# A change to a kernel

A Trainium2 kernel in Tile. Each change is traced through the code before it is run; then its result is given, and at the end why.

## The inputs

From the reference program:

~~~python
D_MODEL = 1024
BATCH = 1
SEQ = 1024
DEPTH = 4
DEC_BATCH = 8
DEC_SEQ = 4
PAST_LEN = 4096
PAGE_SIZE = 128
N_MIXERS = 3
N_LAYERS_A = (DEPTH + 2) // 3
N_LAYERS_B = (DEPTH + 1) // 3
N_LAYERS_C = DEPTH // 3
D_CONV = D_MODEL
CONV_A_WIDTH = 3
N_HEADS = 16
HEAD_DIM = D_MODEL // N_HEADS
N_KV = 2
HPG = N_HEADS // N_KV
D_ATT = N_HEADS * HEAD_DIM
CMP_BLOCK = 32
SLC_BLOCK = 64
CMP_PER_SLC = SLC_BLOCK // CMP_BLOCK
TOP_N = 16
N_LOCAL = 2
WINDOW = 512
Q_BLOCK = 32
NEG_INF = -1e30
FORCE = 1e9
D_RNN = D_MODEL
N_RG_BLOCKS = 4
RG_BLOCK = D_RNN // N_RG_BLOCKS
CONV_C_WIDTH = 4
RG_C = 8.0
ALPHA = (2 * DEPTH) ** 0.25
BETA = (8 * DEPTH) ** -0.25
LN_EPS = 1e-5
kernel_name = 'hybrid_conv_nsa_rglru_deepnorm_step'
~~~

The reference program's inputs, by name, type and shape:

~~~text
x_prompt: float32 [1, 1024, 1024]
x_sample: float32 [8, 4, 1024]
cache_nsa_kv: float32 [1, 320, 128, 4, 2, 64]
cache_nsa_win: float32 [1, 8, 512, 2, 2, 64]
state_conv_a: float32 [2, 8, 2, 1024]
state_lru_h: float32 [1, 8, 1024]
state_lru_conv: float32 [1, 8, 3, 1024]
page_table: int32 [8, 32]
ln_g: float32 [4, 1024]
ln_b: float32 [4, 1024]
a_w_in: float32 [2, 1024, 4096]
a_conv_w: float32 [2, 3, 1024]
a_w_out: float32 [2, 1024, 1024]
b_w_in: float32 [1, 1024, 2864]
b_w_cmp: float32 [1, 2, 32, 2, 64]
b_w_out: float32 [1, 1024, 1024]
c_w_in: float32 [1, 1024, 2048]
c_conv_w: float32 [1, 4, 1024]
c_conv_b: float32 [1, 1024]
c_w_a: float32 [1, 4, 256, 256]
c_b_a: float32 [1, 1024]
c_w_x: float32 [1, 4, 256, 256]
c_b_x: float32 [1, 1024]
c_lam: float32 [1, 1024]
c_w_out: float32 [1, 1024, 1024]
~~~

## The kernel

This version passes the check below. Parts that the changes do not touch are left out, as marked.

~~~python
from contextlib import ExitStack
import numpy as np
import concourse.bass as bass
import concourse.tile as tile
from concourse import mybir
F32 = mybir.dt.float32
F32R = mybir.dt.float32r
I32 = mybir.dt.int32
AF = mybir.ActivationFunctionType
ALU = mybir.AluOpType
AX = mybir.AxisListType
PSUM = bass.MemoryType.PSUM
DRAM = bass.MemoryType.DRAM
P = 128
D = 1024
NCH = 8
TP = 1024
TS = 32
T = TP + TS
TC = 352
# ... lines 21 to 24 left out
BIG = 1e33
LNW = 2112
def shape_constants():
    f = np.float32
    p = np.arange(P)[:, None]
    out = {}
    a = np.arange(1024)[None] - 896
    posm = np.where(a <= p, a - p, -BIG).astype(f)
    w = np.arange(640)[None] - 512
# ... lines 34 to 40 stand in the diff
    r = np.arange(P)
    s, g, t, h = r // 64, r // 32 % 2, r // 8 % 4, r % 8
    slope = (f(2.0) ** (f(-8.0) * (np.arange(1, 17).astype(f)) / f(16))).astype(f)
    srow = slope[g * 8 + h][:, None]
    n = np.arange(128)[None]
    tt = t[:, None]
    out["srow"] = srow
    out["cb"] = (srow * (PAST + tt - (32 * n + 31)).astype(f)).astype(f)
# ... lines 49 to 53 left out
    for pr in range(4):
        kb, kt = np.arange(TS) // 4, np.arange(TS) % 4
# ... lines 56 to 63 left out
    for pr in range(4):
# ... lines 65 to 68 left out
    cols, at = {}, 0
# ... lines 70 to 72 left out
    return np.ascontiguousarray(np.concatenate(list(out.values()), 1).astype(f)), cols
CST, COLS = shape_constants()
SLOPES = (np.float32(2.0) ** (np.float32(-8.0) * (np.arange(1, 17).astype(np.float32)) / np.float32(16))).astype(np.float32)
R_G, R_B, R_CA, R_CC, R_CB, R_BA, R_BX, R_LAM, R_SA, R_SC, R_H = 0, 4, 8, 14, 18, 19, 20, 21, 22, 54, 78
NROWS = 86
class Trunk:
    def __init__(self, ctx, tc, io):
        self.ctx, self.tc, self.nc, self.io = ctx, tc, tc.nc, io
    def pool(self, name, bufs, stack=None, **kw):
        return (stack or self.ctx).enter_context(self.tc.tile_pool(name=name, bufs=bufs, **kw))
# ... lines 83 to 91 stand in the diff
        from concourse.masks import make_identity
        make_identity(nc, self.idf)
        self.ones_m = self.cp.tile([P, P], F32, name="ones_m")
# ... lines 95 to 107 stand in the diff
        return self.ws.tile([P, w], dt, name="ws", tag="ws")
    def ct(self, w=512, dt=F32):
        return self.cc.tile([P, w], dt, name="c", tag="c")
    def cst(self, name, dst):
        a, b = COLS[name]
        self.nc.sync.dma_start(dst, self.io["cst"][:, a:b])
    def params(self, pm):
        nc, io = self.nc, self.io
        self.PT = self.cp.tile([P, NCH, NROWS], F32, name="PT")
        st = self.wsl()
# ... lines 118 to 127 left out
            ps = pm.tile([P, 4, P], F32, name="aux", tag="aux")
# ... lines 129 to 132 left out
    def par(self, c, r):
        return self.PT[:, c, r:r + 1]
    def split(self, hi, lo, src, eng_hi="act", eng_lo="dve"):
        nc = self.nc
        if eng_hi == "act":
            nc.scalar.copy(hi, src)
        else:
            nc.vector.tensor_copy(hi, src)
        e = nc.vector if eng_lo == "dve" else nc.gpsimd
        e.tensor_sub(lo, src, hi.bitcast(F32))
    def get_w(self, key, fn):
        if key not in self.pre:
            self.pre[key] = fn()
        return self.pre.pop(key)
# ... lines 147 to 167 stand in the diff
        return pm.tile([P, 512], F32, name="mm", tag="mm")
    def aux(self, pm, dt=F32):
        return pm.tile([P, 512], dt, name="aux", tag="aux")
    def load_x(self, pm):
        nc, io = self.nc, self.io
        X = [self.view2(self.xt()) for _ in range(NCH)]
        toks = [(i * P, P) for i in range(8)] + [(TP, TS)]
        tiles = []
        for i, (t0, n) in enumerate(toks):
# ... lines 177 to 183 left out
        for grp in (toks[0:3], toks[3:6], toks[6:9]):
# ... lines 185 to 191 left out
    def out_phase(self, pm, wsrc, U, X, ln, lp, res=None, spill=None, final=None, nxt=()):
# ... lines 193 to 198 left out
        W = {}
        order = [(c, j) for c in range(5) for j in range(3)] + [(c, j) for j in range(3) for c in (5, 6, 7)]
        PIECES = ((0, 0), (P, 0), (224, 32))
        def norm(j):
# ... lines 203 to 220 left out
            for q, v in ((0, rs), (1, nb)):
                bp = self.aux(pm)
# ... lines 223 to 230 left out
            for c in range(NCH):
                d = self.ct(TC)
                xh, xl = X[c][:, 0, sl], X[c][:, 1, sl]
                nc.gpsimd.tensor_add(d, xh.bitcast(F32), xl.bitcast(F32))
                nc.vector.tensor_mul(d, d, RB[0])
                nc.vector.tensor_add(d, d, RB[1])
                nc.scalar.activation(d, d, AF.Identity, bias=self.par(c, R_B + ln), scale=self.par(c, R_G + ln))
                if spill is not None:
                    nc.sync.dma_start(spill[c][:, sl], d)
                if final is not None:
# ... lines 241 to 246 stand in the diff
                if c == NCH - 1:
                    self.fetch(nxt)
            sl = slice(j * TC, (j + 1) * TC)
            ps = self.mm(pm)[:, 0:TC]
            self.dense(ps, W[c], U, j)
            y = self.ct(TC)
            xh, xl = X[c][:, 0, sl], X[c][:, 1, sl]
            x = self.ct(TC)
            if res is None:
                nc.gpsimd.tensor_add(x, xh.bitcast(F32), xl.bitcast(F32))
# ... lines 257 to 286 left out
    def layer_a(self, pm, a, X, lp, side=None):
        nc, io = self.nc, self.io
        stt = nc.vector.scalar_tensor_tensor
        win = io["a_w_in"][a]
# ... lines 291 to 345 left out
        win = self.io["a_w_in"][a]
# ... lines 347 to 351 left out
        x, n, r, e, f, c, m, acc = (t[:, i] for i in range(8))
        ts = nc.vector.tensor_scalar
        tt = nc.vector.tensor_tensor
        stt = nc.vector.scalar_tensor_tensor
        ts(out=m, in0=lam, scalar1=-1.0, scalar2=0.0, op0=ALU.mult, op1=ALU.max)
        stt(out=x, in0=lam, scalar=-1.0, in1=lam, op0=ALU.mult, op1=ALU.max)
        ts(out=x, in0=x, scalar1=87.0, scalar2=0.0, op0=ALU.min, op1=ALU.add)
        magic = 12582912.0
        ts(out=n, in0=x, scalar1=1.4426950408889634, scalar2=magic, op0=ALU.mult, op1=ALU.add)
        ts(out=n, in0=n, scalar1=-magic, scalar2=0.0, op0=ALU.add, op1=ALU.add)
        stt(out=r, in0=n, scalar=-0.693359375, in1=x, op0=ALU.mult, op1=ALU.add)
        stt(out=r, in0=n, scalar=2.12194440e-4, in1=r, op0=ALU.mult, op1=ALU.add)
        ts(out=e, in0=r, scalar1=1.0 / 40320, scalar2=-1.0 / 5040, op0=ALU.mult, op1=ALU.add)
# ... lines 365 to 372 left out
        ts(out=f, in0=e, scalar1=2.0, scalar2=0.0, op0=ALU.add, op1=ALU.add)
# ... lines 374 to 376 left out
        ts(out=acc, in0=c, scalar1=1.0 / 17, scalar2=1.0 / 15, op0=ALU.mult, op1=ALU.add)
# ... lines 378 to 381 left out
        ts(out=m, in0=m, scalar1=2.0, scalar2=0.0, op0=ALU.mult, op1=ALU.add)
# ... lines 383 to 385 left out
        ts(out=hb[:, 0], in0=self.PT[:, :, R_BA], scalar1=0.5, scalar2=0.0, op0=ALU.mult, op1=ALU.add)
        ts(out=hb[:, 1], in0=self.PT[:, :, R_BX], scalar1=0.5, scalar2=0.0, op0=ALU.mult, op1=ALU.add)
        return sp, hb
    def layer_c(self, pm, X, lp):
        nc, io = self.nc, self.io
        stt = nc.vector.scalar_tensor_tensor
        win = io["c_w_in"][0]
# ... lines 393 to 494 left out
        prev = None
# ... lines 496 to 506 left out
        win = self.io["c_w_in"][0]
        return [(("c", c), lambda c=c: self.load_w(win[:, c * P:(c + 1) * P])) for c in (0, 1)]
    def make_final(self, pm):
        nc, io = self.nc, self.io
        yp = io["o_y_prompt"][0]
        ys = io["o_y_sample"].rearrange("b t f -> (b t) f")
        state = {}
# ... lines 514 to 533 left out
        nc, io = self.nc, self.io
# ... lines 535 to 537 left out
        src = io["page_table"].rearrange("b p -> p b")
# ... lines 539 to 550 left out
    def compress_part(self, b0):
        nc, io = self.nc, self.io
        acc = self.wsl(1024).rearrange("p (b f) -> p b f", b=4)
        for jg in range(8):
# ... lines 555 to 558 left out
            for b in range(b0, b0 + 4):
                G = self.big()[:, 0:2048]
# ... lines 561 to 573 left out
                yield
        nc.sync.dma_start(self.kcd[:, b0:b0 + 4], acc)
    def kv_weights(self, half, k2):
        nc = self.nc
        c0, nw = D + 384 * half, 384 + 48 * half
        pool, tag = (self.wp, "w") if k2 < 3 else (self.bp, "big")
        w = pool.tile([P, LNW], F32R, name=tag, tag=tag)[:, 0:4 * nw].rearrange("p (a k f) -> p a k f", a=2, k=2)
        st = self.wsl(2 * nw).rearrange("p (k f) -> p k f", k=2)
        nc.sync.dma_start(st, self.io["b_w_in"][0][k2 * 256:(k2 + 1) * 256, c0:c0 + nw].rearrange("(k p) f -> p k f", p=P))
        self.split(w[:, 0], w[:, 1], st, "act", "dve")
# ... lines 584 to 608 stand in the diff
        win_p = io["o_nsa_win_prompt"][0, 0].rearrange("t c g d -> t (c g d)")
        win_s = io["o_nsa_win_sample"][0].rearrange("b t c g d -> b t (c g d)")
        nc.sync.dma_start(win_s[:, 0:508, :], io["cache_nsa_win"][0].rearrange("b t c g d -> b t (c g d)")[:, 4:512, :])
# ... lines 612 to 623 stand in the diff
            if half == 0:
                pc = self.aux(pm)[0:32, 0:256]
            for g4 in range(3):
                tts = range(4 * g4, min(4 * g4 + 4, 9))
                kn = []
                for tt in tts:
                    t0 = tt * P if tt < 8 else T - P
                    ps = self.mm(pm)[:, 0:nw]
                    n = 0
                    for k in range(NCH):
                        xh, xl = X[k][:, 0, t0:t0 + P], X[k][:, 1, t0:t0 + P]
# ... lines 635 to 639 left out
                    kv = self.ct(nw)
# ... lines 641 to 676 left out
                br = half
# ... lines 678 to 681 left out
                if g4 < 2:
                    put_k(br, ps, off + g4 * 512, 512)
                else:
                    self.split(KN[:, br, 0], KN[:, br, 1], ps[:, 96:128], "act", "dve")
            if half == 0:
                kc = self.ct(256)
                nc.vector.tensor_copy(kc[0:32], pc)
                v = kc[0:32, P:256].rearrange("p (g d) -> p g d", g=2)
                self.split(VC[:, :, 0:64], VC[:, :, 64:128], v, "dve", "dve")
# ... lines 691 to 725 stand in the diff
            kh, kl = ks[s]
# ... lines 727 to 738 stand in the diff
        self.cst("sel", sel)
        gm = bs.tile([32, 48], F32, name="gm")
        nc.vector.tensor_copy(gm, B["GS"][96:128])
        GR = bs.tile([P, 4, 3], F32, name="GR")
        ps = self.aux(pm)
        for pr in range(4):
            nc.tensor.matmul(ps[:, pr * 48:(pr + 1) * 48], sel[0:32, pr * P:(pr + 1) * P], gm, start=True, stop=True)
        gt = self.ct(192)
        gt4 = gt.rearrange("p (r b h) -> p r b h", r=4, b=3)
        for pr in range(4):
# ... lines 749 to 756 stand in the diff
            for h in range(16):
                g, hh, r0 = h // 8, h % 8, 64 * (h % 2)
                src = q2[r0:r0 + 64, a, h // 2].rearrange("p (r s t) -> p r s t", r=4, s=2)
                for s in range(2):
                    dst = QB[64 * g:64 * g + 64, a].rearrange("p (r s) m -> p r s m", s=2)[:, :, s]
                    dst = dst[:, :, 64 * s + 32 * g + hh:64 * s + 32 * g + 32:8]
                    eng = nc.vector.tensor_copy if h % 2 else nc.scalar.copy
                    eng(dst, src[:, :, s])
            yield
# ... lines 766 to 770 left out
        PC, DM = pcd[:, 0], pcd[:, 1]
        st = bs.tile([P, 4, 24], F32, name="dst")
        for pr in range(4):
# ... lines 774 to 778 left out
            kk = self.ct(512, F32R).rearrange("p (a n) -> p a n", a=2)
# ... lines 780 to 782 left out
            pcm, t = PC[:, pr], st[:, pr]
# ... lines 784 to 789 left out
            nc.tensor.matmul(ps[:, 0:P], gs, pcm, start=True, stop=True)
            sc = self.ct(512)
            nc.vector.tensor_reduce(out=sc[:, 0:64], in_=ps[:, 0:P].rearrange("p (n q) -> p n q", q=2), axis=AX.X, op=ALU.add)
            nc.vector.memset(sc[:, 0:1], 1e9)
            nc.vector.memset(sc[:, 63:65], 1e9)
            nc.vector.max(out=t[:, 8:16], in_=sc[:, 0:65])
            nc.vector.match_replace(out=sc[:, 128:193], in_to_replace=t[:, 8:16], in_values=sc[:, 0:65], imm_value=-1.0)
            nc.vector.max(out=t[:, 16:24], in_=sc[:, 128:193])
            nc.vector.match_replace(out=sc[:, 256:321], in_to_replace=t[:, 16:24], in_values=sc[:, 128:193], imm_value=-1.0)
# ... lines 799 to 808 stand in the diff
        st = bs.tile([P, 32], F32, name="st", tag="st", bufs=2)
        SN = bs.tile([P, 96], F32, name="SN", tag="SN", bufs=2)
        ntm = SN[:, 64:96]
        a = COLS["ntm"][0] + 32 * pr
        nc.sync.dma_start(ntm, io["cst"][:, a:a + 32])
        def keys(srcs):
            k = self.wp.tile([P, LNW], F32R, name="w", tag="w")[:, 0:2048].rearrange("p (s a n) -> p s a n", s=2, a=2)
            for s in range(2):
                tp = self.aux(pm)
# ... lines 818 to 821 left out
        S = [self.xt(F32)[:, 0:2048].rearrange("p (g f) -> p g f", g=4) for _ in range(2)]
        for br in range(2):
# ... lines 824 to 831 left out
        ks = keys([[wr[:, s, i, 0:P] for i in range(4)] for s in range(2)])
        wb = self.ct(512)
        self.cst("wb", wb)
        ps = self.mm(pm)
        self.scores(ps, QB, ks, pr, 512)
        SW = self.ct(512)
# ... lines 838 to 847 left out
                nc.gpsimd.tensor_scalar(bj[:, i], Dc["DM"][:, pr], -float(4 * jg + i), Dc["srow"], op0=ALU.add, op1=ALU.mult)
# ... lines 849 to 861 left out
        ex(SW, SW, AF.Exp, bias=mw, scale=-1.0, accum_out=st[:, 16:17])
# ... lines 863 to 873 left out
        out.update(S=S, SN=SN, SW=SW, wr=wr)
        yield
    def decode_values(self, pm, B, bs, pr, A, OS):
        nc, Dc = self.nc, self.Dc
        VN = B["VN"]
        S, SN, SW, wr = A["S"], A["SN"], A["SW"], A["wr"]
        fold = bs.tile([P, 64], F32, name="fold", tag="fold", bufs=1)
        self.cst("fold", fold)
        O = [pm.tile([P, 512], F32, name="oo", tag="oo")[:, 0:256] for _ in range(2)]
        cnt = [0, 0]
        total = 32 + 1 + 4 + 2
        def pv(ws, vs, n=P):
            k = len(ws)
            tp = self.aux(pm)
            for i, w in enumerate(ws):
                nc.tensor.transpose(tp[0:n, i * P:(i + 1) * P], w, self.idf)
            pt = self.wsl(1024, F32R)[:, 0:k * 256].rearrange("p (i s a r) -> p i s a r", i=k, s=2, a=2)
            src = tp[0:n, 0:k * P].rearrange("p (i s r) -> p i s r", i=k, s=2)
            nc.scalar.copy(pt[0:n, :, :, 0, :], src)
            nc.vector.tensor_sub(pt[0:n, :, :, 1, :], src, pt[0:n, :, :, 0, :].bitcast(F32))
            for i in range(k):
                for s in range(2):
                    nc.tensor.matmul(O[s], pt[0:n, i, s].rearrange("p a r -> p (a r)"), vs[s][i], start=cnt[s] == 0, stop=cnt[s] == total - 1)
                    cnt[s] += 1
# ... lines 898 to 909 left out
        for br in range(2):
# ... lines 911 to 928 left out
        ps = self.aux(pm)
        for s in range(2):
            nc.tensor.matmul(ps[:, s * 64:(s + 1) * 64], os_[:, s, 0:P], fold, start=True, stop=True)
        for g in range(2):
            for par in range(2):
                for s in range(2):
                    b = 2 * pr + s
                    src = ps[64 * g:64 * g + 64, s * 64 + 32 * g:s * 64 + 32 * g + 32].rearrange("p (t h) -> p t h", t=4)[:, :, par::2]
                    dst = OS[64 * par:64 * par + 64, 4 * g:4 * g + 4, 4 * b:4 * b + 4].rearrange("p c t -> p t c")
                    nc.vector.tensor_copy(dst, src)
        yield
    def decode(self, pm, B, bs, OS):
        prev = None
        for pr in range(5):
            A = {}
            sg = self.decode_scores(pm, B, bs, pr, A) if pr < 4 else iter(())
            vg = self.decode_values(pm, B, bs, pr - 1, prev, OS) if prev is not None else iter(())
            while True:
                a, b = next(sg, 0), next(vg, 0)
# ... lines 948 to 1008 stand in the diff
            nc.vector.reciprocal(st[:, 6:9], st[:, 3:6])
# ... lines 1010 to 1025 stand in the diff
                while i < len(grp):
                    ty, kb, qi = grp[i]
                    two = i + 1 < len(grp) and grp[i + 1][:2] == (ty, kb)
# ... lines 1029 to 1043 stand in the diff
                    S = Ss[qi]
                    if ty == 0:
                        src = S[:, 0:P]
                    elif ty == 1:
                        src = S[:, 32 + kb * P:32 + (kb + 1) * P]
                    else:
                        o = 1056 + kb * P - max(0, (i0 + qi + 1) * P - 640)
                        src = S[:, o:o + P]
                    nc.tensor.transpose(tp[:, b * P:(b + 1) * P], src, self.idf)
                H, L = self.ct(512, F32R), self.ct(512, F32R)
# ... lines 1054 to 1147 stand in the diff
    def tile(self, shape, dtype, name, tag):
        return self.pool.tile(shape, dtype, name=name, tag=tag, bufs=self.bufs[tag])
def trunk(ctx, tc, io, layers="ABCA"):
    k = Trunk(ctx, tc, io)
    k.setup()
    def banks(stack, name):
        return Banks(k.pool(name, 1, stack, space=PSUM), {"mm": 5, "aux": 3})
# ... lines 1155 to 1160 stand in the diff
        pm = banks(c1, "pm_0")
        X = k.load_x(pm)
        k.params(pm)
        side = None
        if "B" in layers:
            k.cache_setup()
            side = k.compress_part(0)
        if layers[0] == "A":
            U = k.layer_a(pm, 0, X, lp, side)
            for _ in side or ():
                pass
            last = layers == "A"
            k.out_phase(pm, io["a_w_out"][0], U, X, 0, lp, final=k.make_final(pm) if last else None,
                        spill=xd if "B" in layers else None, nxt=k.first_b() if "B" in layers else ())
# ... lines 1175 to 1179 left out
    if "B" in layers:
        with ExitStack() as c1:
# ... lines 1182 to 1184 left out
            X = [k.view2(k.xt()) for _ in range(NCH)]
            last = fin == "B"
# ... lines 1187 to 1202 left out
        pm = banks(c1, "pm_3")
# ... lines 1204 to 1213 left out
def kernel(**inputs):
# ... lines 1215 to 1217 left out
    arrays, io = {}, {}
    for name in _INS:
        a = np.ascontiguousarray(inputs[name])
        arrays[f"in_{name}"] = a
        io[name] = nc.dram_tensor(f"in_{name}", a.shape, mybir.dt.from_np(a.dtype), kind="ExternalInput").ap()
    arrays["in_cst"] = CST
    io["cst"] = nc.dram_tensor("in_cst", CST.shape, F32, kind="ExternalInput").ap()
    for name, shape in _OUTS:
        io["o_" + name] = nc.dram_tensor(f"out_{name}", shape, F32, kind="ExternalOutput").ap()
# ... lines 1227 to 1231 left out
~~~

## The check

Each version is built for the chip and then run in the instruction-level simulator with its race detector on. The run must end, and the outputs must be finite and agree with the reference within bounds. A version can fail by a data race, a semaphore race, a deadlock, NaN or inf, wrong values, a read of memory that it has not written, or a refusal by the build. The simulator fills memory that was never written with NaN and refuses most reads of bytes that still belong to an earlier tile. Tile gives a tile its slot at its first write; tiles of one tag take their slots in the order in which the code first writes them, while other ready work may be reordered; a deadlock over slots is found when the kernel is built. The race detector takes semaphore waits and drains, with what follows from them, as order. Queue order serves between TensorE's matmuls and transposes, except in the row-tile case below; on another engine it does not order a compute instruction's write after an earlier compute instruction's read, whatever the distance. It also counts as data races, when nothing orders them, two engines on one PSUM bank and 32-partition quadrant, reads included; two matmuls from different row tiles of one tiling mode into one bank and quadrant; and two Pool instructions in which different Q7 cores both read or both write the same 16 partitions, the cores being counted from each operand's start partition. A wait on an engine's compute instruction covers its earlier compute instructions. Most reads of SBUF or PSUM bytes last written under another tensor's name are refused, padding included.

## Change 1, to the kernel above

~~~diff
--- before.py
+++ after.py
@@ -34,7 +34,7 @@
     posw = np.where((w <= p) & (p - w < 512), w - p, -BIG).astype(f)
     c = 32 * (np.arange(60)[None] - 28) + 31
     posc = np.where(c <= p, c - p, -BIG).astype(f)
-    out["posm"] = np.concatenate([posc, posm, posw], 1)
+    out["posm"] = -np.concatenate([posc, posm, posw], 1)
     out["eb"] = (np.arange(60)[None] == 28 + p // 32).astype(f)
     out["m31"] = (p >= 31).astype(f)
     out["idxb"] = ((p % 4) * 8 + np.arange(8)[None]).astype(f)
@@ -83,9 +83,8 @@
     def setup(self):
         nc = self.nc
         self.cp = self.pool("const", 1)
-        self.xp = self.pool("x", 8)
         self.wp = self.pool("w", 3)
-        self.bp = self.pool("big", 9)
+        self.bp = self.pool("big", 17)
         self.dp = self.pool("scratch", 1, space=DRAM)
         self.pre = {}
         self.idf = self.cp.tile([P, P], F32, name="idf")
@@ -95,13 +94,13 @@
         nc.vector.memset(self.ones_m, 1.0 / D)
     def work(self, stack, nws, ncc):
         self.nwork = getattr(self, "nwork", 0) + 1
-        self.ws = self.pool(f"ws{self.nwork}", nws, stack)
+        self.ws = self.pool(f"ws{self.nwork}", nws, stack) if nws else None
         self.cc = self.pool(f"c{self.nwork}", ncc, stack)
     def small(self, stack):
         self.nsmall = getattr(self, "nsmall", 0) + 1
         return self.pool(f"l{self.nsmall}", 1, stack)
     def xt(self, dt=F32R, w=LNW):
-        return self.xp.tile([P, w], dt, name="x", tag="x")
+        return self.bp.tile([P, w], dt, name="x", tag="big")
     def big(self, dt=F32, w=LNW):
         return self.bp.tile([P, w], dt, name="big", tag="big")
     def wsl(self, w=1088, dt=F32):
@@ -147,21 +146,32 @@
     def fetch(self, items):
         for key, fn in items:
             self.pre[key] = fn()
-    def load_w(self, src, lo="dve"):
+    def load_w(self, src, lo="dve", small=False):
         nc = self.nc
+        if small:
+            w = self.wp.tile([P, LNW], F32R, name="w", tag="w")[:, 0:2048].rearrange("p (a k f) -> p a k f", a=2, k=8)
+            for i in range(2):
+                st = self.ct(512).rearrange("p (k f) -> p k f", k=4)
+                nc.sync.dma_start(st, src[512 * i:512 * i + 512].rearrange("(k p) f -> p k f", p=P))
+                self.split(w[:, 0, 4 * i:4 * i + 4], w[:, 1, 4 * i:4 * i + 4], st, "act", lo)
+            return w
         st = self.wsl(1024).rearrange("p (k f) -> p k f", k=8)
         nc.sync.dma_start(st, src.rearrange("(k p) f -> p k f", p=P))
         w = self.wp.tile([P, LNW], F32R, name="w", tag="w")[:, 0:2048].rearrange("p (a k f) -> p a k f", a=2, k=8)
         self.split(w[:, 0], w[:, 1], st, "act", lo)
         return w
-    def dense(self, ps, w, X, j, last=None):
-        nc = self.nc
+    def dense(self, ps, w, X, j):
+        for _ in self.dense_steps(ps, w, X, slice(j * TC, (j + 1) * TC)):
+            pass
+    def dense_steps(self, ps, w, X, sl):
         n = 0
         for k in range(NCH):
-            xh, xl = X[k][:, 0, j * TC:(j + 1) * TC], X[k][:, 1, j * TC:(j + 1) * TC]
+            xh, xl = X[k][:, 0, sl], X[k][:, 1, sl]
             for a, b in ((w[:, 0, k], xh), (w[:, 0, k], xl), (w[:, 1, k], xh)):
-                nc.tensor.matmul(ps, a, b, start=n == 0, stop=n == 23)
+                self.nc.tensor.matmul(ps, a, b, start=n == 0, stop=n == 23)
                 n += 1
+            if k % 2:
+                yield
     def view2(self, t):
         return t[:, 0:2 * T].rearrange("p (a n) -> p a n", a=2)
     def mm(self, pm):
@@ -241,6 +251,8 @@
                     final(c, j, d)
                 else:
                     self.split(xh, xl, d, "act", "pool" if c % 4 == 0 else "dve")
+                    if spill is not None:
+                        nc.sync.dma_start(self.xs[c][:, :, sl].bitcast(F32), X[c][:, :, sl].bitcast(F32))
         for c, j in order:
             if c not in W:
                 W[c] = self.get_w((ln, "out", c), lambda: self.load_w(wsrc[:, c * P:(c + 1) * P]))
@@ -584,25 +596,51 @@
         return w
     def first_b(self):
         return [(("kv", 0, k2), lambda k2=k2: self.kv_weights(0, k2)) for k2 in range(3)]
-    def b_project(self, pm, X, bs, side):
+    def q_stack(self, q, ps, c, sl, n):
+        nc = self.nc
+        g = c // 4
+        rh, rl = slice(64 * g, 64 * g + 64), slice(64 - 64 * g, 128 - 64 * g)
+        for hl in range(2):
+            sc = -0.125 / float(SLOPES[2 * c + hl])
+            src = ps[64 * hl:64 * hl + 64, 0:n]
+            nc.scalar.activation(q[rh, hl, sl], src, AF.Copy, scale=sc)
+            nc.vector.scalar_tensor_tensor(out=q[rl, hl, sl], in0=src, scalar=sc, in1=q[rh, hl, sl].bitcast(F32), op0=ALU.mult, op1=ALU.subtract)
+    def q_tile(self):
+        return self.big(F32R)[:, 0:2048].rearrange("p (a n) -> p a n", a=2)
+    def b_queries(self, pm, X, bs):
+        nc = self.nc
+        win = self.io["b_w_in"][0]
+        QS = bs.tile([P, NCH, TS], F32, name="QS")
+        q0 = self.q_tile()
+        for c in range(NCH):
+            W = self.get_w(("q", c), lambda: self.load_w(win[:, c * P:(c + 1) * P]))
+            for j in range(3) if c == 0 else (3,):
+                ps = self.mm(pm)[:, 0:TC]
+                if j < 3:
+                    self.dense(ps, W, X, j)
+                    self.q_stack(q0, ps, 0, slice(j * TC, min((j + 1) * TC, TP)), TC if j < 2 else 320)
+                else:
+                    for _ in self.dense_steps(ps[:, 320:352], W, X, slice(TP, T)):
+                        pass
+                if j >= 2:
+                    nc.vector.tensor_scalar(out=QS[:, c], in0=ps[:, 320:352], scalar1=-0.125, scalar2=None, op0=ALU.mult)
+        return QS, q0
+    def b_project(self, pm, X, bs, ds, side):
         nc, io = self.nc, self.io
-        win = io["b_w_in"][0]
-        K = {}
-        for br in range(2):
-            for g in range(2):
-                K[br, g] = self.view2(self.big(F32R))
+        K = [self.big(F32R).rearrange("p (g n) -> p g n", g=2) for _ in range(2)]
+        KL = self.big(F32R).rearrange("p (b n) -> p b n", b=2)
         V = [self.big(F32R)[:, 0:2048].rearrange("p (g t f) -> p g t f", g=2, t=8) for _ in range(2)]
         VC = bs.tile([32, 2, P], F32R, name="VC")
-        KN = bs.tile([P, 2, 2, TS], F32R, name="KN")
-        VN = bs.tile([32, 2, 2, P], F32R, name="VN")
+        KN = ds.tile([P, 2, 2, TS], F32R, name="KN")
+        VN = ds.tile([32, 2, 2, P], F32R, name="VN")
         G = bs.tile([P, 8, 48], F32, name="G")
-        GS = bs.tile([P, 48], F32, name="GSm")
+        GS = ds.tile([P, 48], F32, name="GSm")
         wcm = self.ct(256)
         for q in range(4):
             nc.sync.dma_start(wcm[32 * q:32 * q + 32].rearrange("j (c f) -> j c f", c=2), io["b_w_cmp"][0].rearrange("c j g d -> j c (g d)"))
-        eb = bs.tile([P, 60], F32, name="eb")
+        eb = ds.tile([P, 60], F32, name="eb")
         self.cst("eb", eb)
-        m31 = bs.tile([P, 1], F32, name="m31")
+        m31 = ds.tile([P, 1], F32, name="m31")
         self.cst("m31", m31)
         rows_p = io["o_nsa_rows_prompt"][0, 0].rearrange("t c g d -> t (c g d)")
         rows_s = io["o_nsa_rows_sample"][0].rearrange("b t c g d -> (b t) (c g d)")
@@ -612,12 +650,12 @@
         def put_k(br, ps, g0, n):
             off = 32 if br == 0 else 0
             for g in range(2):
-                kd = K[br, g]
+                kd = K[br]
                 r0, r1 = slice(64 * g, 64 * g + 64), slice(64 - 64 * g, 128 - 64 * g)
                 sl = slice(g0, g0 + n)
-                nc.scalar.copy(kd[r0, 0, sl], ps[r0, 0:n])
-                nc.scalar.copy(kd[r1, 0, sl], ps[r0, 0:n])
-                nc.vector.tensor_sub(kd[0:64, 1, sl], ps[r0, 0:n], kd[r0, 0, sl].bitcast(F32))
+                nc.scalar.copy(kd[r0, g, sl], ps[r0, 0:n])
+                nc.scalar.copy(kd[r1, g, sl], ps[r0, 0:n])
+                nc.vector.tensor_sub(KL[r0, br, sl], ps[r0, 0:n], kd[r0, g, sl].bitcast(F32))
         for half in range(2):
             nw = 384 + 48 * half
             Wk = [self.get_w(("kv", half, k2), lambda: self.kv_weights(half, k2)) for k2 in range(4)]
@@ -691,35 +729,7 @@
                 ps = self.aux(pm)
                 nc.tensor.transpose(ps[:, 0:32], kc[0:32, 0:P], self.idf[0:32, 0:32])
                 put_k(0, ps, 0, 32)
-        qd = self.dp.tile([NCH, P, TP], F32, name="qd")
-        QS = bs.tile([P, NCH, TS], F32, name="QS")
-        for c in range(NCH):
-            W = self.load_w(win[:, c * P:(c + 1) * P])
-            next(side, None)
-            for j in range(3):
-                ps = self.mm(pm)[:, 0:TC]
-                self.dense(ps, W, X, j)
-                n = TC if j < 2 else 320
-                q = self.ct(TC)
-                nc.scalar.activation(q[:, 0:n], ps[:, 0:n], AF.Copy, scale=-0.125)
-                nc.sync.dma_start(qd[c][:, j * TC:j * TC + n], q[:, 0:n])
-                if j == 2:
-                    nc.vector.tensor_scalar(out=QS[:, c], in0=ps[:, 320:352], scalar1=-0.125, scalar2=None, op0=ALU.mult)
-        return dict(K=K, V=V, VC=VC, KN=KN, VN=VN, G=G, GS=GS, QS=QS, qd=qd)
-    def b_gate_path(self, pm, X, zd):
-        nc = self.nc
-        win = self.io["b_w_in"][0]
-        for c in range(NCH):
-            W = self.load_w(win[:, 1840 + c * P:1840 + (c + 1) * P])
-            for j in range(3):
-                sl = slice(j * TC, (j + 1) * TC)
-                ps = self.mm(pm)[:, 0:TC]
-                self.dense(ps, W, X, j)
-                th = self.ct(TC)
-                nc.scalar.activation(th, ps, AF.Tanh, scale=0.5)
-                nc.vector.scalar_tensor_tensor(out=th, in0=th, scalar=1.0, in1=ps, op0=ALU.add, op1=ALU.mult)
-                nc.sync.dma_start(zd[c][:, sl], th)
-                yield
+        return dict(K=K, KL=KL, V=V, VC=VC, KN=KN, VN=VN, G=G, GS=GS)
     def scores(self, ps, QB, ks, pr, n):
         m = 0
         for s in range(2):
@@ -727,12 +737,8 @@
             for a, k in ((0, kh), (0, kl), (1, kh)):
                 self.nc.tensor.matmul(ps[:, 0:n], QB[:, a, 2 * pr + s], k, start=m == 0, stop=m == 5)
                 m += 1
-    def decode_prepare(self, pm, B, bs):
-        nc, io = self.nc, self.io
-        ts = nc.vector.tensor_scalar
-        Dc = {}
-        srow = bs.tile([P, 1], F32, name="srow")
-        self.cst("srow", srow)
+    def decode_gates(self, pm, B, bs):
+        nc = self.nc
         ghm = bs.tile([P, 16], F32, name="ghm")
         self.cst("ghm", ghm)
         sel = self.ct(512)
@@ -749,8 +755,17 @@
             nc.vector.tensor_tensor(out=gt4[:, pr], in0=ps[:, pr * 48:(pr + 1) * 48].rearrange("p (b h) -> p b h", b=3),
                                     in1=ghm.unsqueeze(1).to_broadcast([P, 3, 16]), op=ALU.mult)
         nc.vector.tensor_reduce(out=GR, in_=gt4, axis=AX.X, op=ALU.add)
+        self.Dc["GR"] = GR
+        for pr in range(4):
+            pcm = self.Dc["PC"][:, pr]
+            nc.gpsimd.tensor_scalar(pcm, pcm, GR[:, pr, 0:1], 1.0, op0=ALU.mult, op1=ALU.mult)
+    def decode_prepare(self, pm, QS, bs):
+        nc, io = self.nc, self.io
+        ts = nc.vector.tensor_scalar
+        srow = bs.tile([P, 1], F32, name="srow")
+        self.cst("srow", srow)
         q2 = self.ct(512, F32R).rearrange("p (a c n) -> p a c n", a=2, c=NCH)
-        self.split(q2[:, 0], q2[:, 1], B["QS"], "dve", "dve")
+        self.split(q2[:, 0], q2[:, 1], QS, "dve", "dve")
         QB = self.big(F32R)[:, 0:2048].rearrange("p (a b m) -> p a b m", a=2, b=NB)
         nc.gpsimd.memset(QB.bitcast(F32), 0.0)
         for a in range(2):
@@ -799,10 +814,8 @@
             ts(out=sc[:, 384:448], in0=sc[:, 256:320], scalar1=0.0, scalar2=BIG, op0=ALU.is_ge, op1=ALU.mult)
             nc.vector.tensor_tensor(out=DM[:, pr].rearrange("p (n q) -> p n q", q=2), in0=di.rearrange("p (n q) -> p n q", q=2),
                                     in1=sc[:, 384:448].unsqueeze(2).to_broadcast([P, 64, 2]), op=ALU.add)
-            nc.gpsimd.tensor_scalar(pcm, pcm, GR[:, pr, 0:1], 1.0, op0=ALU.mult, op1=ALU.mult)
             yield
-        Dc.update(GR=GR, QB=QB, PC=PC, DM=DM, srow=srow)
-        self.Dc = Dc
+        self.Dc = dict(QB=QB, PC=PC, DM=DM, srow=srow)
     def decode_scores(self, pm, B, bs, pr, out):
         nc, io, Dc = self.nc, self.io, self.Dc
         QB, GR, KN = Dc["QB"], Dc["GR"], B["KN"]
@@ -948,61 +961,71 @@
                 if a == 0 and b == 0:
                     break
             prev = A
-    def prompt_attention(self, ctx, B, OS, zd, ud, bs):
+    def prompt_attention(self, ctx, B, X, q0, OS, ud, bs):
         nc = self.nc
-        K, V, VC, G = B["K"], B["V"], B["VC"], B["G"]
+        K, KL, V, VC, G = B["K"], B["KL"], B["V"], B["VC"], B["G"]
+        win = self.io["b_w_in"][0]
         psS = self.pool("psS", 2, ctx, space=PSUM)
-        psT = self.pool("psT", 3, ctx, space=PSUM)
+        psT = self.pool("psT", 2, ctx, space=PSUM)
         psO = self.pool("psO", 1, ctx, space=PSUM)
-        posm = self.big()
-        posm = posm[:, 0:1724]
+        psD = self.pool("psD", 1, ctx, space=PSUM)
+        zd = self.dp.tile([NCH, P, T], F32, name="zd")
+        pp = self.pool("att", 1, ctx)
+        posm = self.big()[:, 0:1724]
         self.cst("posm", posm)
         C0, S0, W0 = 0, 60, 60 + 1024
-        def smax(h, hl, q, bias, i, S):
-            g = h // 8
-            ks, kw = K[0, g], K[1, g]
+        ring = [self.big(), self.wp.tile([P, LNW], F32, name="w", tag="w")]
+        ring += [pp.tile([P, 1696], F32, name=f"pr{i}") for i in range(NRING - 2)]
+        NR = len(ring)
+        Q = {0: q0}
+        def smax(h, i, S):
+            g, hl = h // 8, h % 2
+            kr = slice(64 * g, 64 * g + 64)
+            q = Q[h // 2]
             n = (i + 1) * P
             W = min(n, 640)
             w0 = n - W
-            qs, qh = q[:, hl, i * P:(i + 1) * P], q[0:64, hl, i * P:(i + 1) * P]
-            def mm(o, k, a, b):
-                nc.tensor.matmul(o, qs, k[:, 0, a:b], start=True, stop=False)
-                nc.tensor.matmul(o, qh, k[0:64, 1, a:b], start=False, stop=True)
+            qs, qh = q[:, hl, i * P:(i + 1) * P], q[kr, hl, i * P:(i + 1) * P]
+            sl = float(SLOPES[h])
+            def mm(o, br, a, b):
+                nc.tensor.matmul(o, qs, K[br][:, g, a:b], start=True, stop=False)
+                nc.tensor.matmul(o, qh, KL[kr, br, a:b], start=False, stop=True)
             A = psS.tile([P, 2, 512], F32, name="A")
             wide = n + 32 > 512
             if not wide:
-                mm(A[:, 0, 0:n + 32], ks, 0, n + 32)
-                csl, ssl, bsl = A[:, 0, 0:32], A[:, 0, 32:32 + n], bias[:, S0 + 1024 - n:S0 + 1024]
+                mm(A[:, 0, 0:n + 32], 0, 0, n + 32)
+                csl, ssl, bsl = A[:, 0, 0:32], A[:, 0, 32:32 + n], posm[:, S0 + 1024 - n:S0 + 1024]
                 out = S[:, 32:32 + n]
             else:
                 w = n // 2
                 c0 = 32 if w + 32 <= 512 else 0
-                mm(A[:, 0, 0:c0 + w], ks, 32 - c0, 32 + w)
-                mm(A[:, 1, 0:w], ks, 32 + w, 32 + n)
+                mm(A[:, 0, 0:c0 + w], 0, 32 - c0, 32 + w)
+                mm(A[:, 1, 0:w], 0, 32 + w, 32 + n)
                 f = A.rearrange("p a b -> p (a b)")
                 ssl = f[:, c0:c0 + 2 * (512 - c0)].rearrange("p (a b) -> p a b", a=2)[:, :, 0:w]
                 csl = A[:, 0, 0:32]
-                bsl = bias[:, S0 + 1024 - n:S0 + 1024].rearrange("p (a b) -> p a b", a=2)
+                bsl = posm[:, S0 + 1024 - n:S0 + 1024].rearrange("p (a b) -> p a b", a=2)
                 out = S[:, 32:32 + n].rearrange("p (a b) -> p a b", a=2)
             yield
             Bq = psS.tile([P, 2, 512], F32, name="A")
             if W <= 512:
-                mm(Bq[:, 0, 0:W], kw, w0, n)
-                wsl, wbs, wout = Bq[:, 0, 0:W], bias[:, W0 + 640 - W:W0 + 640], S[:, 1056:1056 + W]
+                mm(Bq[:, 0, 0:W], 1, w0, n)
+                wsl, wbs, wout = Bq[:, 0, 0:W], posm[:, W0 + 640 - W:W0 + 640], S[:, 1056:1056 + W]
             else:
-                mm(Bq[:, 0, 0:320], kw, w0, w0 + 320)
-                mm(Bq[:, 1, 0:320], kw, w0 + 320, n)
-                wsl, wbs, wout = Bq[:, :, 0:320], bias[:, W0:W0 + 640].rearrange("p (a b) -> p a b", a=2), S[:, 1056:1696].rearrange("p (a b) -> p a b", a=2)
+                mm(Bq[:, 0, 0:320], 1, w0, w0 + 320)
+                mm(Bq[:, 1, 0:320], 1, w0 + 320, n)
+                wsl, wbs, wout = Bq[:, :, 0:320], posm[:, W0:W0 + 640].rearrange("p (a b) -> p a b", a=2), S[:, 1056:1696].rearrange("p (a b) -> p a b", a=2)
             if wide and c0 == 0:
-                mm(Bq[:, 0, 320:352], ks, 0, 32)
+                mm(Bq[:, 0, 320:352], 0, 0, 32)
                 csl = Bq[:, 0, 320:352]
             yield
             st = bs.tile([P, 9], F32, name="ast", tag="ast", bufs=4)
             def ttr(o, a, b, k):
-                nc.vector.tensor_tensor_reduce(out=o, in0=a, in1=b, scale=1.0, scalar=3e38, op0=ALU.add, op1=ALU.min, accum_out=st[:, k:k + 1])
+                nc.vector.tensor_tensor_reduce(out=o, in0=a, in1=b, scale=sl, scalar=3e38, op0=ALU.add, op1=ALU.min, accum_out=st[:, k:k + 1])
             ttr(out, ssl, bsl, 1)
-            ttr(S[:, 0:32], csl, bias[:, C0 + 28 - 4 * i:C0 + 60 - 4 * i], 0)
+            ttr(S[:, 0:32], csl, posm[:, C0 + 28 - 4 * i:C0 + 60 - 4 * i], 0)
             ttr(wout, wsl, wbs, 2)
+            yield
             parts = ((1, 32, n), (0, 0, 32), (2, 1056, W))
             for k, a, m in parts:
                 nc.scalar.activation(S[:, a:a + m], S[:, a:a + m], AF.Exp, bias=st[:, k:k + 1], scale=-1.0, accum_out=st[:, 3 + k:4 + k])
@@ -1010,16 +1033,19 @@
             for k, a, m in parts:
                 nc.gpsimd.tensor_scalar(S[:, a:a + m], S[:, a:a + m], G[:, i, 16 * k + h:16 * k + h + 1], st[:, 6 + k:7 + k], op0=ALU.mult, op1=ALU.mult)
             yield
-        def pv(h, i0, Ss, OF):
-            g, par = h // 8, h % 2
-            O = psO.tile([P, 256], F32, name="O")
+        O2 = psO.tile([P, 2, 256], F32, name="O")
+        def pv_groups(i0):
             full = [(0, 0)] + [(1, kb) for kb in range(i0 + 1)] + [(2, kb) for kb in range(max(0, i0 - 3), i0 + 1)]
-            single = [(1, i0 + 1, 1), (2, i0 + 1, 1)] + ([(2, i0 - 4, 0)] if i0 >= 4 else [])
             slots = []
             for ty, kb in full:
                 slots += [(ty, kb, 0), (ty, kb, 1)]
-            slots += single
-            total = 2 * (len(full) + len(single))
+            slots += [(1, i0 + 1, 1), (2, i0 + 1, 1)] + ([(2, i0 - 4, 0)] if i0 >= 4 else [])
+            return slots, [slots[a:a + 4] for a in range(0, len(slots), 4)]
+        def pv(unit, h, i0, Ss, OF):
+            g, par = h // 8, h % 2
+            O = O2[:, unit % 2]
+            slots, groups = pv_groups(i0)
+            total = 2 * len({(ty, kb) for ty, kb, _ in slots})
             done = [0]
             def mm(grp, H, L):
                 i = 0
@@ -1029,15 +1055,14 @@
                     w = 2 if two else 1
                     kk = 32 if ty == 0 else P
                     v = VC[:, g] if ty == 0 else V[ty - 1][:, g, kb]
-                    q0 = 0 if two else qi
+                    o0 = 0 if two else qi
                     for M in (H, L):
-                        nc.tensor.matmul(O[:, q0 * P:(q0 + w) * P], v[0:kk], M[0:kk, i * P:(i + w) * P], start=done[0] == 0, stop=done[0] == total - 1,
+                        nc.tensor.matmul(O[:, o0 * P:(o0 + w) * P], v[0:kk], M[0:kk, i * P:(i + w) * P], start=done[0] == 0, stop=done[0] == total - 1,
                                          skip_group_check=True)
                         done[0] += 1
                     i += w
             queue = []
-            for a in range(0, len(slots), 4):
-                grp = slots[a:a + 4]
+            for grp in groups:
                 n = len(grp) * P
                 tp = psT.tile([P, 512], F32, name="T")
                 for b, (ty, kb, qi) in enumerate(grp):
@@ -1054,94 +1079,141 @@
                 nc.scalar.copy(H[:, 0:n], tp[:, 0:n])
                 nc.vector.tensor_sub(L[:, 0:n], tp[:, 0:n], H[:, 0:n].bitcast(F32))
                 queue.append((grp, H, L))
-                if len(queue) > 2:
+                if len(queue) > PVLAG:
                     mm(*queue.pop(0))
                 yield
             for x in queue:
                 mm(*x)
-            t1 = self.ct(256)
             rs = slice(64 * par, 64 * par + 64)
-            nc.scalar.copy(t1[0:64], O[64:128])
-            nc.vector.tensor_add(OF[rs, i0 * P:(i0 + 2) * P], O[0:64], t1[0:64])
+            nc.scalar.copy(OF[rs, 256:512], O[64:128])
+            nc.vector.tensor_add(OF[rs, 0:256], O[0:64], OF[rs, 256:512])
             yield
-        def finish(c, OF):
-            nc.vector.tensor_copy(OF[:, TP:T], OS[:, c])
-            z = self.wsl(T)
-            nc.sync.dma_start(z, zd[c])
-            nc.gpsimd.tensor_mul(OF, OF, z)
-            nc.sync.dma_start(ud[c], OF)
-        pend = []
-        steps = {0: 3, 2: 5, 4: 6, 6: 7}
-        def run_pv():
-            h, i0, Ss, OF = pend.pop(0)
-            yield from pv(h, i0, Ss, OF)
-            if h % 2 and i0 == 6:
-                finish(h // 2, OF)
-        for c in range(NCH):
-            qr = self.wp.tile([P, LNW], F32, name="w", tag="w")[:, 0:2048].rearrange("p (a n) -> p a n", a=2)
-            for hl in range(2):
-                for dup in range(2):
-                    nc.sync.dma_start(qr[64 * dup:64 * dup + 64, hl], B["qd"][c][64 * hl:64 * hl + 64, :])
-            q = self.wp.tile([P, LNW], F32R, name="w", tag="w")[:, 0:2048].rearrange("p (a n) -> p a n", a=2)
-            for hl in range(2):
-                nc.scalar.copy(q[:, hl], qr[:, hl])
-                nc.gpsimd.tensor_sub(q[64:128, hl], qr[64:128, hl], q[64:128, hl].bitcast(F32))
-            OF = self.xt(F32)[:, 0:T]
-            for hl in range(2):
-                h = 2 * c + hl
-                bias = self.big()[:, 0:1724]
-                nc.gpsimd.tensor_scalar(bias, posm, -float(SLOPES[h]), 1.0, op0=ALU.mult, op1=ALU.mult)
-                for i0 in (0, 2, 4, 6):
-                    Ss = [self.xt(F32)[:, 0:1696] for _ in range(2)]
-                    gens = [smax(h, hl, q, bias, i0 + k, Ss[k]) for k in range(2)]
-                    pend.append((h, i0, Ss, OF))
-                    pg = run_pv() if len(pend) > 2 else iter(())
-                    n = steps[(i0 + 4) % 8] + 1
-                    acc = 0.0
-                    for gen in gens:
-                        for _ in gen:
-                            acc += n / 6
-                            while acc >= 1:
-                                next(pg, None)
-                                acc -= 1
-                    for _ in pg:
-                        pass
-        while pend:
-            for _ in run_pv():
-                pass
+        def emit_u(c, t0, n, o, z):
+            nc.gpsimd.tensor_mul(o, o, z)
+            u = (self.ct(512, F32R) if n > TS else bs.tile([P, 64], F32R, name="us", tag="us", bufs=2)).rearrange("p (a n) -> p a n", a=2)
+            self.split(u[:, 0], u[:, 1], o, "act", "pool")
+            nc.sync.dma_start(ud[c][:, :, t0:t0 + n].bitcast(F32), u.bitcast(F32))
+        jobs = [("z", 0)] + [x for c in range(1, NCH) for x in (("q", c), ("z", c))]
+        Wn = {}
+        def weight(k):
+            if k < len(jobs) and k not in Wn:
+                ty, c = jobs[k]
+                Wn[k] = self.load_w(win[:, (1840 if ty == "z" else 0) + c * P:(1840 if ty == "z" else 0) + (c + 1) * P], "pool", small=True)
+        def projections():
+            for k, (ty, c) in enumerate(jobs):
+                weight(k)
+                weight(k + 1)
+                if ty == "q":
+                    Q[c] = self.q_tile()
+                for j in range(3):
+                    ps = psD.tile([P, 512], F32, name="D")[:, 0:TC]
+                    sl = slice(j * TC, (j + 1) * TC)
+                    for i, _ in enumerate(self.dense_steps(ps, Wn[k], X, sl)):
+                        if i == 3:
+                            if ty == "q":
+                                self.q_stack(Q[c], ps, c, slice(j * TC, min((j + 1) * TC, TP)), TC if j < 2 else 320)
+                            else:
+                                th = self.ct(TC)
+                                nc.scalar.activation(th, ps, AF.Tanh, scale=0.5)
+                                nc.vector.scalar_tensor_tensor(out=th, in0=th, scalar=1.0, in1=ps, op0=ALU.add, op1=ALU.mult)
+                                nc.sync.dma_start(zd[c][:, sl], th)
+                                if j == 2:
+                                    emit_u(c, TP, TS, OS[:, c], th[:, 320:352])
+                        yield
+                state["jobs"] = k + 1
+        state = {"jobs": 0, "acc": 0.0}
+        proj = projections()
+        def fill(x):
+            state["acc"] += x
+            while state["acc"] >= 1:
+                next(proj, None)
+                state["acc"] -= 1
+        def need(k):
+            while state["jobs"] < k:
+                next(proj)
+        units = [(2 * c + hl, i0) for c in range(NCH) for i0 in (0, 2, 4, 6) for hl in range(2)]
+        OFs = {}
+        def run_pv(k):
+            h, i0 = units[k]
+            if h % 2 == 0:
+                OFs[h // 2, i0] = self.ct(512)
+            OF = OFs[h // 2, i0]
+            yield from pv(k, h, i0, [ring[(2 * k + q) % NR][:, 0:1696] for q in range(2)], OF)
+            if h % 2:
+                c = h // 2
+                need(2 * c + 1)
+                z = self.ct(256)
+                nc.sync.dma_start(z, zd[c][:, i0 * P:(i0 + 2) * P])
+                emit_u(c, i0 * P, 256, OF[:, 0:256], z)
+        prev, pvg = None, iter(())
+        left = 0
+        for t in range(2 * len(units) + NR + 1):
+            k = (t - NR + 1) // 2
+            if (t - NR + 1) % 2 == 0 and 0 <= k < len(units):
+                pvg = run_pv(k)
+                left = len(pv_groups(units[k][1])[1]) + 1
+                half = left // 2
+            if t < 2 * len(units):
+                h, i0 = units[t // 2]
+                need(2 * (h // 2))
+                cur = smax(h, i0 + t % 2, ring[t % NR])
+                next(cur)
+            else:
+                cur = None
+            if prev is not None:
+                next(prev)
+            todo = half if left and (t - NR + 1) % 2 == 0 else left
+            a = (todo + 1) // 2
+            for _ in range(a):
+                next(pvg, None)
+                fill(FILL / 4)
+            if cur is not None:
+                next(cur)
+            fill(FILL / 2)
+            for _ in range(todo - a):
+                next(pvg, None)
+            left -= todo
+            if left <= 0:
+                for _ in pvg:
+                    pass
+            if cur is not None:
+                next(cur)
+            prev = cur
     def layer_b(self, X, stack, bs):
         nc = self.nc
-        zd = self.dp.tile([NCH, P, T], F32, name="zd")
-        ud = self.dp.tile([NCH, P, T], F32, name="ud")
+        ud = self.dp.tile([NCH, P, 2, T], F32R, name="ud")
         OS = bs.tile([P, NCH, TS], F32, name="OS")
         side = self.compress_part(4)
+        with ExitStack() as c1:
+            ds = self.small(c1)
+            with ExitStack() as c2:
+                self.work(c2, 3, 8)
+                pm = Banks(self.pool("pm_b", 1, c2, space=PSUM), {"mm": 5, "aux": 3})
+                QS, q0 = self.b_queries(pm, X, ds)
+                B = self.b_project(pm, X, bs, ds, side)
+                for _ in side:
+                    pass
+                for _ in self.decode_prepare(pm, QS, ds):
+                    pass
+                self.decode_gates(pm, B, ds)
+            with ExitStack() as c2:
+                self.work(c2, 4, 5)
+                pm = Banks(self.pool("pm_d", 1, c2, space=PSUM), {"mm": 2, "aux": 4, "oo": 2})
+                self.decode(pm, B, ds, OS)
+        X = [self.view2(self.xt()) for _ in range(NCH)]
+        for c in range(NCH):
+            nc.sync.dma_start(X[c].bitcast(F32), self.xs[c].bitcast(F32))
         with ExitStack() as c2:
-            self.work(c2, 3, 8)
-            pm = Banks(self.pool("pm_b", 1, c2, space=PSUM), {"mm": 5, "aux": 3})
-            B = self.b_project(pm, X, bs, side)
-            for _ in side:
-                pass
-            prep = self.decode_prepare(pm, B, bs)
-            for k, _ in enumerate(self.b_gate_path(pm, X, zd)):
-                next(prep, None)
-            for _ in prep:
-                pass
-        with ExitStack() as c2:
-            self.work(c2, 4, 5)
-            pm = Banks(self.pool("pm_d", 1, c2, space=PSUM), {"mm": 2, "aux": 4, "oo": 2})
-            self.decode(pm, B, bs, OS)
-        with ExitStack() as c2:
-            self.work(c2, 3, 8)
-            self.prompt_attention(c2, B, OS, zd, ud, bs)
+            self.work(c2, 0, 8)
+            self.prompt_attention(c2, B, X, q0, OS, ud, bs)
         self.work(stack, 3, 8)
         U = []
         for c in range(NCH):
-            st = self.wsl(T)
-            nc.sync.dma_start(st, ud[c])
             u = self.view2(self.big(F32R))
-            self.split(u[:, 0], u[:, 1], st, "act", "dve" if c % 2 else "pool")
+            nc.sync.dma_start(u.bitcast(F32), ud[c].bitcast(F32))
             U.append(u)
         return U
+NRING, PVLAG, FILL = 4, 1, 1.7
 class Banks:
     def __init__(self, pool, bufs):
         self.pool, self.bufs = pool, bufs
@@ -1155,6 +1227,7 @@
     done = len(layers)
     fin = layers[-1]
     xd = k.dp.tile([NCH, P, T], F32, name="xd")
+    k.xs = k.dp.tile([NCH, P, 2, T], F32R, name="xs")
     with ExitStack() as c1:
         lp = k.small(c1)
         k.work(c1, 5, 7)
~~~

### Trace

1. The diff, in order.
 - `posm` is negated in `shape_constants`.
 - The pool `x` goes; `xt()` now takes tag `big`, and `big` grows from 9 to 17. The pool `w` stays at 3.
 - `work` allows zero `ws` slots.
 - `load_w` gains `small`, staged through `ct(512)`. `dense` becomes a generator, `dense_steps`.
 - `out_phase` spills the split X into `self.xs`.
 - New `q_stack`, `q_tile` and `b_queries`. `b_project` loses the q loop and `b_gate_path` goes; K becomes two tiles plus `KL`. KN, VN, GSm, eb and m31 move to `ds`.
 - `decode_gates` is split out of `decode_prepare`.
 - `prompt_attention` is rewritten with a ring of four score tiles, projections interleaved, and PSUM pools psS, psT, psO, psD.
 - `layer_b` calls `b_queries` before `b_project`, then reloads X from `xs`.
 - `trunk` declares `k.xs`.

2. `posm` and the scores. `q_stack` scales by `-0.125 / slope`, and `ttr` forms `slope * (psum + posm)`. With `posm` negated this gives -(0.125 qk + slope*pos). The accumulator takes the min, and `Exp` has scale -1.0 and that min as bias, so it yields exp(score - max). Masked entries are +1e33 times a slope of at most 0.71, finite, and exp gives 0 wherever the row has an unmasked entry. The values agree.

3. Layout of q and K. For g = 0, c is 0..3: q rows 0:64 hold the high part and rows 64:128 the low part. `K[br][:, g]` holds the K high part in both halves, since `kd[r0]` and `kd[r1]` both copy `ps[r0]`. The 128-row product is qh·kh + ql·kh. The second matmul pairs `q[kr]` (high) with `KL[kr]`, both starting at row 64*g. For g = 1 the rows swap consistently. `scalar_tensor_tensor` has one PSUM input and one SBUF input, which is legal.

4. PSUM in attention: psS is 2 tiles of two banks (4), psT 2, psO 1, psD 1: eight banks. `O2` halves share one bank, and each unit's first matmul starts the group. Can two units overlap there? `pvg` of unit k is drained by `if left <= 0` before unit k+1 begins, so the groups are not open together.

5. Space: 8 + 9 = 17 tiles of 8448 bytes, unchanged. In attention two extra ring tiles add 2*1696*4 = 13568 bytes, while three `ws` slots of up to 4352 bytes go (13056). Moving tiles to `ds` frees more there, and growth is small.

6. Tag `big` in attention: X 8, q0 1, K 2, KL 1, V 2, posm 1, ring 1 make 16, and Q[1] makes 17. Does Q[2] wait for a reader that is itself behind it? Q[2] belongs to job 3, whose first step is number 36 of the projections. Each c supplies about 26*0.425 + 16*0.85 = 24.65 steps against 24 used, so Q[2] starts midway through c = 1, after q0's last reader at t = 15. The same spacing holds for later c. It closes.

7. Tag `w` in attention: `ring[1]` holds one slot for the whole phase; W[k] and W[k+1] take the other two. `weight(k+1)` is issued when job k begins, and job k-1's matmuls are already written. Two slots suffice.

8. Tag `w` at entry to layer B. Layer A calls `out_phase(..., nxt=k.first_b() if "B" in layers else ())`, and `fetch` runs each item. `first_b` returns `[(("kv", 0, k2), ...) for k2 in range(3)]`. In `kv_weights`, `pool, tag = (self.wp, "w") if k2 < 3 else (self.bp, "big")`, so k2 = 0, 1, 2 each take a `w` tile and write it by `split`. These three follow the weights of c = 5, 6, 7 and get their slots as those end. They fill all three slots of `self.wp = self.pool("w", 3)`.

9. Who reads those three? Only `Wk = [self.get_w(("kv", half, k2), ...) for k2 in range(4)]` in `b_project`, and the matmuls below it. Before the change `b_project` did that first and called `load_w` for q afterwards. Now `layer_b` runs `QS, q0 = self.b_queries(pm, X, ds)` first.

10. First trip of `b_queries`, c = 0: `self.get_w(("q", c), ...)` finds no such key in `self.pre`, since `first_b` fetches only kv keys. It calls `load_w`, which takes `self.wp.tile(..., tag="w")`. This is the fourth live `w` tile against three slots. Its first write, the `split`, waits until one of kv(0,0), kv(0,1), kv(0,2) is released.

11. Could the scheduler bring the kv matmuls forward, since ready work may be reordered? They write `ps = self.mm(pm)[:, 0:nw]`, tag `mm` of the same `pm_b` pool (5 slots). Tiles of one tag are first written in code order. `b_queries` writes its `mm` tiles earlier: three for c = 0, then one per c, ten in all. The first is filled by `self.dense(ps, W, X, j)`, whose matmul needs the W of step 10. So no `mm` tile of `b_project` can be first written before it.

12. The ring is: q weight c = 0 waits for a `w` slot; that slot waits for the kv matmuls; their `mm` tile waits its turn behind the first q `mm` tile; that tile waits for the q weight. The free `mm` slots do not help, because the order of first writes binds rather than the count. No printed line of `layer_b` reads or drops `self.pre` in between. Lines 1182 to 1202 are partly left out; `get_w` for kv keys appears only in `b_project`, and the printed `first_b` is unaltered.

13. Remaining places, briefly. `xs` is written per slice in DRAM by `out_phase` and read under the same name. `ud` is written by `emit_u` for all of 0..T: 256 columns for each i0, plus 32 at TP. `decode_gates` scales PC after `decode_prepare` has used it unscaled, as before.

14. Weighing: values, banks and space hold in the places traced. The cycle of step 12 depends on no timing, as it is fixed by three slots and the code order of first writes. It would be met when the build assigns slots, before any simulation. The forecast is a slot deadlock at the first q weight of layer B.

Verdict before the run: it deadlocks (chance of passing: 5 in 100).

### Result

The version deadlocked.

~~~text
DeadlockException: Deadlock detected!
Tile w_4843 (needed by I-4844, InstTensorCopy from kernel.py::137) is waiting for a slot of tag 'w' (without tag= or offset=, a tile's tag is its name) of pool 'w' (bufs=3); all of that tag's slots are held by w_4231, w_4236, w_4241.
Tile ws_4996 (needed by I-4997, InstDMACopy from kernel.py::159) is waiting for a slot of tag 'ws' (without tag= or offset=, a tile's tag is its name) of pool 'ws2' (bufs=3); all of that tag's slots are held by ws_4841, ws_4934, ws_4965.
Tile SN_7267 (needed by I-7268, InstDMACopy from kernel.py::826) is waiting for a slot of tag 'SN' (without tag= or offset=, a tile's tag is its name) of pool 'l3' (bufs=2); all of that tag's slots are held by SN_6399, SN_6705.
Tile fold_7316 (needed by I-7317, InstDMACopy from kernel.py::112) is waiting for a slot of tag 'fold' (without tag= or offset=, a tile's tag is its name) of pool 'l3' (bufs=1); all of that tag's slots are held by fold_6754.
If the tiles on a line above must be live at the same time, raise bufs= for their tag or give some of them another tag.
  line 1300, in kernel: with tile.TileContext(nc) as tc:
~~~

## Trying a fix

Steps 8 to 12 found this fault. In the first line, `w_4843`, the first q weight, waits in pool `w` (bufs=3) behind `w_4231`, `w_4236` and `w_4241`, the prefetched kv weights. The `ws`, `SN` and `fold` lines likely follow from it. The prefetch must match the first reader, `b_queries`.

~~~diff
--- before.py
+++ after.py
@@ -596,5 +596,6 @@
         return w
     def first_b(self):
-        return [(("kv", 0, k2), lambda k2=k2: self.kv_weights(0, k2)) for k2 in range(3)]
+        win = self.io["b_w_in"][0]
+        return [(("q", c), lambda c=c: self.load_w(win[:, c * P:(c + 1) * P])) for c in range(3)]
     def q_stack(self, q, ps, c, sl, n):
         nc = self.nc
~~~

The three prefetched weights are now q weights 0 to 2, read first and in order; q weight 3 reuses the slot of weight 0, and the kv weights follow when the q weights end. Three `ws` stagings are fetched as before, each 1024 wide instead of 768, within slots that `load_w` already uses. The rewritten attention phase and its races were hidden by this deadlock and are the main risk. Chance of passing: 66 in 100.

The patched version passed the check.

The pass shows the deadlock gone, with all four waits of the message, and no second fault behind it in the rewritten attention phase; the patched version was not run on a chip. The patch cures the fault. The change's order of phases stays, and the prefetch stays too, now for three q weights. Given up is the early load of three kv weights, which `b_project` now loads itself.

## Why change 1 failed

The deciding rule comes from the check's text: tiles of one tag are first written in the order in which the code writes them, so free `mm` slots could not let the kv matmuls go ahead of those of `b_queries`. Before the change `b_project` read the prefetched kv weights first and loaded q weights afterwards, which protected the same prefetch.

On a chip. The build stops while the instructions are being ordered, so no program exists and nothing reaches a chip.

The trace in hindsight. The forecast of a deadlock was right, and steps 8 to 12 decided it; the message bears them out. Step 12 leaned on left-out lines 1182 to 1202 for the absence of another reader of the kv keys, and the message agrees with that.

Step 6 is loose for c = 0, where `run_pv` starts late, fewer than 24 steps are supplied and `need(1)` in `run_pv` makes up the rest, but it reaches a sound bound. Recounted from the code, each c makes 26 calls of `fill(FILL / 4)` over its four values of i0 and two heads, and 16 calls of `fill(FILL / 2)`, and the projections need 24 steps per c.

The deadlock left steps 2, 3, 6, 7 and 13 and the question of step 4 unsettled, since the build stopped and nothing was run. The patched version's pass agrees with the trace's conclusions on values, banks, space and the other slots. The trace named no second fault, and none showed.

To carry over. When a change reorders phases that draw on weights prefetched into a small pool, compare the prefetched keys with the first keys the new order asks for, and count the slots held until their readers come.
